# A change to a kernel

A Trainium2 kernel in Tile for eight cores. Each change is traced through the code before it is run; then its result is given, and at the end why.

## The inputs

From the reference program:

~~~python
D_MODEL = 1024
BATCH = 1
SEQ = 256
DEPTH = 1
SSD_EXPAND = 2
SSD_INNER = SSD_EXPAND * D_MODEL
SSD_HEAD_DIM = 64
SSD_HEADS = SSD_INNER // SSD_HEAD_DIM
SSD_GROUPS = 4
SSD_STATE = 128
SSD_CONV = 4
SSD_CHUNK = 128
XBC_WIDTH = SSD_INNER + 2 * SSD_GROUPS * SSD_STATE
DIFF_HEADS = 8
DIFF_HEAD_DIM = D_MODEL // (2 * DIFF_HEADS)
DIFF_V_DIM = 2 * DIFF_HEAD_DIM
DIFF_WIDTH = DIFF_HEADS * DIFF_V_DIM
Q_BLOCK = 128
REL_BUCKETS = 32
REL_MAX_DIST = 128
MEM_LEN = 256
MEM_HEADS = 4
MEM_HEAD_DIM = D_MODEL // MEM_HEADS
N_EXPERTS = 64
TOP_K = 8
N_EXPERT_GROUPS = 8
TOP_GROUPS = 4
EXPERT_FF = 256
SHARED_FF = 256
ROUTED_SCALE = 2.5
DN_ALPHA = (2.0 * DEPTH) ** 0.25
DN_BETA = (8.0 * DEPTH) ** -0.25
NORM_EPS = 1e-5
IN_WIDTH = SSD_INNER + XBC_WIDTH + SSD_HEADS + 3 * DIFF_WIDTH + 2 * D_MODEL
kernel_name = "hybrid_ssd_diffattn_moe_deepnorm"
~~~

The reference program's inputs, by name, type and shape, before any split over the cores:

~~~text
x: bfloat16 [1, 256, 1024]
mem: bfloat16 [1, 256, 1024]
w_in: bfloat16 [1, 1024, 10272]
conv_w: bfloat16 [1, 4, 3072]
conv_b: bfloat16 [1, 3072]
dt_bias: bfloat16 [1, 32]
a_log: bfloat16 [1, 32]
d_skip: bfloat16 [1, 32]
ssd_norm_g: bfloat16 [1, 2048]
lambda_q1: bfloat16 [1, 64]
lambda_k1: bfloat16 [1, 64]
lambda_q2: bfloat16 [1, 64]
lambda_k2: bfloat16 [1, 64]
subln_g: bfloat16 [1, 128]
rel_bias: bfloat16 [32, 8]
w_ssd_br: bfloat16 [1, 2048, 1024]
w_diff_br: bfloat16 [1, 1024, 1024]
w_mix_out: bfloat16 [1, 1024, 1024]
ln1_g: bfloat16 [1, 1024]
ln1_b: bfloat16 [1, 1024]
w_cq: bfloat16 [1, 1024, 1024]
w_ckv: bfloat16 [1, 1024, 2048]
w_co: bfloat16 [1, 1024, 1024]
ln2_g: bfloat16 [1, 1024]
ln2_b: bfloat16 [1, 1024]
w_router: bfloat16 [1, 1024, 64]
router_bias: bfloat16 [1, 64]
w_exp_gu: bfloat16 [1, 64, 1024, 512]
w_exp_down: bfloat16 [1, 64, 256, 1024]
w_sh_gu: bfloat16 [1, 1024, 512]
w_sh_down: bfloat16 [1, 256, 1024]
ln3_g: bfloat16 [1, 1024]
ln3_b: bfloat16 [1, 1024]
~~~

## The kernel

This version passes the check below. Parts that the changes do not touch are left out, as marked.

~~~python
import math
import numpy as np
import ml_dtypes
import concourse.bass as bass
from concourse import mybir
from concourse.kernels.custom_comms import mesh
BF = mybir.dt.bfloat16
FH = mybir.dt.float16
F32 = mybir.dt.float32
AF = mybir.ActivationFunctionType
OP = mybir.AluOpType
AX = mybir.AxisListType
G = [list(range(8))]
ALPHA = 2.0 ** 0.25
EPS = 1e-5
LAM_INIT = 0.8 - 0.6 * math.exp(0.0)
NEG = -1e30
CAP = 64
DEPTH = 6
def input_shard_spec():
    A = ("core_a", "core_b", "hbm")
    return {
        "dt_bias": (None, A),
        "a_log": (None, A),
        "d_skip": (None, A),
        "w_ssd_br": (None, None, A),
        "w_diff_br": (None, None, A),
        "w_mix_out": (None, A, None),
        "w_cq": (None, "hbm", ("core_a", "core_b")),
        "w_co": (None, ("core_a", "core_b"), "hbm"),
        "w_exp_gu": (None, A, None, None),
        "w_exp_down": (None, A, None, None),
        "w_sh_down": (None, A, None),
    }
def _consts():
    i = np.arange(128)
    ident = np.eye(128)
    tri = (i[:, None] <= i[None, :]).astype(np.float32)
    tris = (i[:, None] < i[None, :]).astype(np.float32)
    neg = np.where(i[None, :] < i[:, None], NEG, 0.0)
    ones = np.ones((128, 128))
    rowsel = (i[None, :] // 32 == i[:, None]).astype(np.float32)
    cb = np.concatenate([ident, tri, tris, neg, ones, rowsel], axis=1).astype(ml_dtypes.bfloat16)
    lnm = (i[:, None] % 32 == i[None, :] % 32).astype(np.float32) / 1024.0
    cf = np.concatenate([lnm, np.tile(np.arange(64, dtype=np.float32) - 1e4, (128, 1))], axis=1).astype(np.float32)
    r = np.arange(512)
    rr = np.where(r < 256, r, r - 512)
    dist = 128 - rr
    d = np.maximum(dist, 1).astype(np.float32)
    large = 16 + (np.log(d / np.float32(16)) / np.float32(math.log(8.0)) * np.float32(16)).astype(np.int32)
    large = np.minimum(large, 31)
    bk = np.where(dist < 0, 32, np.where(dist < 16, np.maximum(dist, 0), large))
    oh = (np.arange(33)[:, None] == bk[None, :]).astype(ml_dtypes.bfloat16)
    return cb, cf, oh
def kernel(tc, ins, outs):
    nc = tc.nc
    te, ve, se, ge, sy = nc.tensor, nc.vector, nc.scalar, nc.gpsimd, nc.sync
    pid = nc.sync.partition_id()
    grp = nc.sync.snap(pid // 2)
# ... lines 60 to 63 left out
    tz_d = nc.dram_tensor("toepl_scr", [128 * 512], BF)
    from contextlib import ExitStack
    with tc.sbuf_pool(name="sb", bufs=1) as P, tc.psum_pool(name="ps", bufs=8) as PP:
        cnt = [0]
        early = ExitStack()
        E = early.enter_context(tc.tile_pool(name="early", bufs=1))
        pools = [E]
        def ps(shape, dt=F32):
            cnt[0] += 1
            return PP.tile(shape, dt, name=f"ps{cnt[0]}", tag="ps")
        def sb(shape, dt, name, keep=False, tag=None):
            return (P if keep else pools[0]).tile(shape, dt, name=name, **({"tag": tag} if tag else {}))
        def mm(out, lhsT, rhs, start=True, stop=True, **kw):
            te.matmul(out, lhsT, rhs, start=start, stop=stop, skip_group_check=True, **kw)
        nosync = mybir.DependencyInfo(mybir.DependencyClass.NoSync, mybir.DependencyReason.DATA)
        sync = mybir.DependencyInfo(mybir.DependencyClass.Sync, mybir.DependencyReason.DATA)
        acts = {"group": [], "pre": None}
        def paced(dma, inst):
            tc.add_manual_dep(dma.ins, inst.ins.name, sync, reason="dma pacing")
        def act(out, in_, func, **kw):
            i_ = se.activation(out, in_, func, **kw)
            if func not in (AF.Square, AF.Copy, AF.Identity):
                if acts["pre"] is not None:
                    tc.add_manual_dep(i_.ins, acts["pre"].ins.name, nosync, reason="table set")
                acts["group"].append(i_)
            return i_
        def table_set(name):
            p_ = se.preload_act_table_set(name)
            for g_ in acts["group"]:
                tc.add_manual_dep(p_.ins, g_.ins.name, nosync, reason="table set")
            if acts["pre"] is not None:
                tc.add_manual_dep(p_.ins, acts["pre"].ins.name, nosync, reason="table set")
            acts["group"], acts["pre"] = [], p_
        def silu_set():
            table_set("silu_and_others")
        def exp_set():
            table_set("natural_log_exp_and_others")
        def tanh_set():
            table_set("exp_and_others")
        def warm(n):
            pw = ps([128, 128])
            for _ in range(n):
                mm(pw[:], ident, ident)
        def coll(out, in_, stream, **kw):
            mesh.tile_mesh_einops_device(tc, out, in_, replica_groups=G, stream=stream, **kw)
        def load(t, src):
            return sy.dma_start(out=t, in_=src)
        def pload(t, src):
            return ge.dma_start(out=t, in_=src)
        exp_set()
        win = ins["w_in"][0].rearrange("(k p) e -> p k e", p=128)
        cbt = sb([128, 768], BF, "cbt", keep=True)
        load(cbt[:, 0:128], cb_d[:, 0:128])
        ident, tri, tris, negm, ones, rowsel = [cbt[:, i * 128:(i + 1) * 128] for i in range(6)]
        identh = sb([128, 128], FH, "identh", keep=True)
        ve.tensor_copy(identh[:], ident)
        x_sb = sb([128, 2, 1024], BF, "x_sb", tag="xm")
        xsrc = ins["x"][0].rearrange("(t p) d -> p t d", p=128)
# ... lines 122 to 124 left out
        wdt = sb([128, 8, 4], BF, "wdt")
        load(wdt[:], win[:, :, bass.ds(pid * 4 + 5120, 4)])
        def sload(t, src):
            return se.dma_start(out=t, in_=src)
        apid = nc.scalar.partition_id()
        agrp = nc.scalar.snap(apid // 2)
        rb = sb([1, 8 + 256 + 64 + 4], BF, "rb", keep=True)
        sload(rb[:, 0:4], ins["dt_bias"][:, :])
        sload(rb[:, 4:8], ins["a_log"][:, :])
        cw = sb([5, 4, 128], BF, "cw")
        sload(cw[0:4, 0:2, :], ins["conv_w"][0][:, bass.ds(apid * 256, 256)].rearrange("k (n c) -> k n c", c=128))
        sload(cw[4:5, 0:2, :], ins["conv_b"][:, bass.ds(apid * 256, 256)].rearrange("k (n c) -> k n c", c=128))
        sload(cw[0:4, 2:4, :], ins["conv_w"][0][:, 2048:3072].rearrange("k (n g c) -> k g n c", n=2, c=128)[:, bass.ds(agrp, 1)].rearrange("k g n c -> k (g n) c"))
        sload(cw[4:5, 2:4, :], ins["conv_b"][:, 2048:3072].rearrange("k (n g c) -> k g n c", n=2, c=128)[:, bass.ds(agrp, 1)].rearrange("k g n c -> k (g n) c"))
        relx = sb([33, 1], BF, "relx")
        ve.memset(relx[32:33, :], NEG)
        sload(relx[0:32, :], ins["rel_bias"][:, bass.ds(apid, 1)])
        oht = sb([33, 512], BF, "oht")
        sload(oht[:], oh_d[:, :])
        gpid = nc.gpsimd.partition_id()
        pr = sb([3, 128], BF, "pr")
        pload(pr[0:2, :], ins["ssd_norm_g"][0, bass.ds(gpid * 256, 256)].rearrange("(k p) -> k p", p=128))
        pload(pr[2:3, :], ins["subln_g"][:, :])
        pload(rb[:, 328:332], ins["d_skip"][:, :])
        for n, nm in enumerate(("lambda_q1", "lambda_k1", "lambda_q2", "lambda_k2")):
            pload(rb[:, 8 + n * 64:72 + n * 64], ins[nm][:, :])
        pload(rb[:, 264:328], ins["router_bias"][:, :])
        wxs = sb([128, 8, 256], BF, "wxs")
        wbc = sb([128, 8, 256], BF, "wbc")
        load(wbc[:, :, 0:128], win[:, :, bass.ds(grp * 128 + 4096, 128)])
        load(wbc[:, :, 128:256], win[:, :, bass.ds(grp * 128 + 4608, 128)])
        load(wxs[:], win[:, :, bass.ds(pid * 256 + 2048, 256)])
        wqkv = sb([128, 3, 8, 128], BF, "wqkv")
        wz = sb([128, 8, 256], BF, "wz")
        for n in range(3):
            if n == 2:
                load(wz[:], win[:, :, bass.ds(pid * 256, 256)])
            load(wqkv[:, n], win[:, :, bass.ds(pid * 128 + 5152 + 1024 * n, 128)])
        mhalf = sb([128, 2], F32, "mhalf")
        ve.memset(mhalf[:], -0.5)
        epst = sb([128, 1], F32, "epst", keep=True)
        ve.memset(epst[:], EPS)
        def rsqrt(out, in_, scale, name):
            t_ = sb(list(in_.shape), F32, name)
            act(t_[:], in_, AF.Ln, bias=epst[:], scale=scale)
            act(out, t_[:], AF.Exp, scale=-0.5)
        def transposed(src, name, engs, tag=None, dt=BF):
            dst = sb([128, 8, 256], dt, name, tag=tag)
            for t in range(2):
                for hk in range(2):
                    pt = ps([128, 4, 128], dt)
                    for k in range(4):
                        kk = hk * 4 + k
                        te.transpose(pt[:, k, :], src(t, kk), ident if dt == BF else identh)
                    o = dst[:, hk * 4:hk * 4 + 4, t * 128:(t + 1) * 128]
                    if engs[(t * 2 + hk) % len(engs)] == "s":
                        se.copy(o, pt[:])
                    else:
                        ve.tensor_copy(o, pt[:])
            return dst
# ... lines 185 to 189 left out
        p1 = ps([128, 8])
        mm(p1[:], ones[0:1, :], rb[:, 0:8])
        prb0 = sb([128, 8], F32, "prb0")
        ve.tensor_copy(prb0[:], p1[:])
# ... lines 194 to 236 left out
        for c in range(2):
# ... lines 238 to 242 left out
            L = sb([128, 4, 128], FH, f"L{c}")
# ... lines 244 to 253 left out
        def conv(n):
            pc = ps([128, 256])
            for tp in range(4):
                mm(pc[:], dg[:, n, tp, :], upad[:, n, tp:tp + 256], tp == 0, tp == 3)
            act(cv[:, n, :], pc[:], AF.Silu, bias=cwc[:, n, 4:5])
# ... lines 259 to 269 left out
        p3 = ps([128, 512])
        mm(p3[:], relx[:, 0:1].to_broadcast([33, 128]), oht[:])
        ext = sb([128, 512], BF, "ext")
        ve.tensor_scalar_mul(ext[:], p3[:], 8.0)
        p1b = ps([128, 324])
        mm(p1b[:], ones[0:1, :], rb[:, 8:332])
        prb = sb([128, 324], F32, "prb", keep=True)
        ve.tensor_copy(prb[:], p1b[:])
        p2b = ps([128, 4], BF)
        te.transpose(p2b[:, 0:3], pr[:], ident[0:3, 0:3])
        prc = sb([128, 3], F32, "prc")
        ve.tensor_scalar_mul(prc[:], p2b[:, 0:3], 0.25)
        lsum = sb([128, 2], F32, "lsum")
        lpr = sb([128, 2, 64], F32, "lpr")
        lq = prb[:, 0:256].rearrange("p (a b c) -> p a b c", a=2, b=2)
        ve.tensor_tensor(lpr[:], lq[:, :, 0, :], lq[:, :, 1, :], op=OP.mult)
        ve.reduce_sum(lsum[:], lpr[:], axis=AX.X)
        sg8 = sb([128, 1], F32, "sg8")
        ve.tensor_scalar_mul(sg8[:], prc[:, 2:3], 2.0 * (1.0 - LAM_INIT))
# ... lines 289 to 292 left out
        wg = sb([128, 8, 256], BF, "wg")
        load(wg[:, :, 128:256], win[:, :, bass.ds(pid * 128 + 9248, 128)])
        load(wg[:, :, 0:128], win[:, :, bass.ds(pid * 128 + 8224, 128)])
        tz = sb([128, 256], BF, "tz")
        load(tz[:], bass.AP(tz_d, 0, [[511, 128], [1, 256]]))
        mem_sb = sb([128, 2, 1024], BF, "mem_sb", tag="xm")
        load(mem_sb[:], ins["mem"][0].rearrange("(t p) d -> p t d", p=128))
        wk = sb([128, 8, 256], BF, "wk")
        wv = sb([128, 8, 256], BF, "wv")
        ckv = ins["w_ckv"][0].rearrange("(k p) e -> p k e", p=128)
        load(wk[:], ckv[:, :, bass.ds(grp * 256, 256)])
        wcq = sb([128, 4, 256], BF, "wcq")
        load(wcq[:], ins["w_cq"][0].rearrange("(k p) e -> p k e", p=128))
        load(wv[:], ckv[:, :, bass.ds(grp * 256 + 1024, 256)])
        wco = sb([128, 2, 512], BF, "wco")
        load(wco[:], ins["w_co"][0].rearrange("(k p) e -> p k e", p=128))
        wdb = sb([128, 8, 128], BF, "wdb")
        load(wdb[:], ins["w_diff_br"][0].rearrange("(p k) e -> p k e", k=8))
        wsb = sb([128, 16, 128], BF, "wsb")
        load(wsb[:].rearrange("p (r j) e -> p r (j e)", j=2), ins["w_ssd_br"][0].rearrange("(r p j) e -> p r (j e)", p=128, j=2))
        wgu, wdn = [], []
        def alloc_expert(e, keep):
            wgu.append(sb([128, 8, 512], BF, f"wgu{e}", keep=keep))
            wdn.append(sb([128, 2, 1024], BF, f"wdn{e}", keep=keep))
        pieces = []
        def piece(t, src, inst):
            d_ = load(t, src)
            if inst is not None:
                paced(d_, inst)
            if len(pieces) >= DEPTH:
                paced(d_, pieces[-DEPTH])
            pieces.append(d_)
        def load_gu(e, inst=None):
            gsrc = ins["w_exp_gu"][0, e].rearrange("(k p) f -> p k f", p=128)
            for hh in range(8):
                piece(wgu[e][:, hh, :], gsrc[:, hh, :], inst)
        def load_dn(e, inst=None):
            dsrc = ins["w_exp_down"][0, e].rearrange("(k p) f -> p k f", p=128)
            for hh in range(4):
                piece(wdn[e][:, hh // 2, (hh % 2) * 512:(hh % 2) * 512 + 512], dsrc[:, hh // 2, (hh % 2) * 512:(hh % 2) * 512 + 512], inst)
        for e in range(3):
            alloc_expert(e, True)
        xo = sb([128, 256], BF, "xo", keep=True)
        for q in range(4):
            for t in range(2):
                pload(xo[q * 32 + t * 16:q * 32 + t * 16 + 16, :],
                      ins["x"][0][bass.ds(gpid * 16 + t * 128, 16), q * 256:(q + 1) * 256])
        lnp = sb([4, 6, 256], BF, "lnp", keep=True)
        for n, nm in enumerate(("ln1_g", "ln1_b", "ln2_g", "ln2_b", "ln3_g", "ln3_b")):
            pload(lnp[:, n, :], ins[nm][0].rearrange("(q c) -> q c", q=4))
        pbt = ps([128, 128], FH)
        te.transpose(pbt[:], cv[:, 2, 0:128], identh)
        Btok = sb([128, 128], FH, "Btok")
        ve.tensor_copy(Btok[:], pbt[:])
        CE = sb([128, 4, 128], BF, "CE")
        ve.tensor_tensor(CE[:], ea[:], cv[:, 3, 128:256].unsqueeze(1).to_broadcast([128, 4, 128]), op=OP.mult)
        Ms = []
        for c in range(2):
            pcb = ps([128, 128])
            mm(pcb[:], cv[:, 2, c * 128:(c + 1) * 128], cv[:, 3, c * 128:(c + 1) * 128])
            cbs = sb([128, 128], BF, f"cbs{c}")
            se.copy(cbs[:], pcb[:])
            M = sb([128, 4, 128], BF, f"M{c}")
            ve.tensor_tensor(M[:], Ls[c][:], cbs[:].unsqueeze(1).to_broadcast([128, 4, 128]), op=OP.mult)
            Ms.append(M)
        pxt = ps([128, 2, 256], FH)
        for c in range(2):
            for n in range(2):
                te.transpose(pxt[:, c, n * 128:(n + 1) * 128], cv[:, n, c * 128:(c + 1) * 128], identh)
        X = sb([128, 2, 4, 64], FH, "X")
        Xd = sb([128, 4, 64], FH, "Xd")
        ve.tensor_tensor(Xd[:], pxt[:, 0, :].rearrange("p (h d) -> p h d", h=4),
                         dco[:].unsqueeze(2).to_broadcast([128, 4, 64]), op=OP.mult)
        for c in range(2):
            ve.tensor_tensor(X[:, c], pxt[:, c, :].rearrange("p (h d) -> p h d", h=4),
                             dtt[:, c * 4:c * 4 + 4].unsqueeze(2).to_broadcast([128, 4, 64]), op=OP.mult)
        pst = ps([128, 256])
        mm(pst[:], Btok[:], Xd[:].rearrange("p h d -> p (h d)"))
# ... lines 371 to 384 left out
        OT = sb([128, 256], FH, "OT")
# ... lines 386 to 393 left out
        with tc.manual_schedule(engines={mybir.EngineType.PE}):
# ... lines 395 to 429 left out
            for i in (1, 0):
# ... lines 431 to 441 left out
                At[i] = sb([128, 2, 128], FH, f"At{i}")
                se.copy(At[i][:, 0:i + 1, :], pat[:, 0:i + 1, :])
            Ys = sb([128, 2, 256], BF, "Ys")
            Yu = sb([128, 2, 256], BF, "Yu")
            yf = sb([128, 2, 256], F32, "yf")
            ysq = sb([128, 2, 256], BF, "ysq")
            for n in range(2):
                ve.scalar_tensor_tensor(yf[:, n, :], cv[:, n, :], dcol[:, n:n + 1], py[:, n, :], op0=OP.mult, op1=OP.add)
                ve.tensor_tensor(Yu[:, n, :], yf[:, n, :], sz[:, n, :], op=OP.mult)
                act(ysq[:, n, :], Yu[:, n, :], AF.Square)
                ys_i = ve.tensor_scalar_mul(Ys[:, n, :], Yu[:, n, :], prc[:, n:n + 1])
            memT = transposed(lambda t, k: mem_sb[:, t, k * 128:(k + 1) * 128], "memT", "sv", "dg")
            kT = sb([128, 2, 256], BF, "kT")
            vT = sb([128, 2, 256], BF, "vT")
            Ag = sb([128, 8, 1024], BF, "Ag", keep=True)
            Bg = sb([128, 8, 1024], BF, "Bg", keep=True)
            wqT = sb([128, 2, 512], BF, "wqT")
            for n in range(2):
                pw = ps([128, 4, 128], BF)
                for k in range(4):
                    te.transpose(pw[:, k, :], wcq[:, k, n * 128:(n + 1) * 128], ident)
                se.copy(wqT[:, n, :], pw[:].rearrange("p k d -> p (k d)"))
            def kv(dst, w, ns=(0, 1)):
                for n in ns:
                    pk = ps([128, 256])
                    for k in range(8):
                        mm(pk[:], w[:, k, n * 128:(n + 1) * 128], memT[:, k, :], k == 0, k == 7)
                    ve.tensor_copy(dst[:, n, :], pk[:])
            for i in (1, 0):
                po = ps([128, 128])
                for kb in range(i + 1):
                    mm(po[:], At[i][:, kb, :], vt[:, kb, :], kb == 0, kb == i)
                o1[i] = sb([128, 128], F32, f"o1{i}")
                ve.tensor_scalar_mul(o1[i][:], po[:], rs[i][:, 0:1])
                osq = sb([128, 128], F32, f"osq{i}")
                act(osq[:], o1[i][:], AF.Square, accum_out=os_[:, i:i + 1])
            ve.tensor_scalar(os_[:], os_[:], 1.0 / 128, EPS, op0=OP.mult, op1=OP.add)
            ge.tensor_tensor(os_[:], os_[:], mhalf[:], op=OP.pow)
            def lload(t, src):
                paced(load(t, src), ys_i)
            wmx = sb([128, 1024], BF, "wmx", keep=True)
            lload(wmx[:], ins["w_mix_out"][0])
            cft = sb([128, 192], F32, "cft", keep=True)
            lload(cft[:], cf_d[:, :])
            lnm, iota = cft[:, 0:128], cft[:, 128:192]
            wrt = sb([128, 8, 64], BF, "wrt", keep=True)
            lload(wrt[:].rearrange("p (q j) e -> p q (j e)", j=2), ins["w_router"][0].rearrange("(q p j) e -> p q (j e)", p=128, j=2))
            wsg = sb([128, 8, 2, 32], BF, "wsg", keep=True)
            shg = ins["w_sh_gu"][0].rearrange("(k p) e -> p k e", p=128)
            lload(wsg[:, :, 0, :], shg[:, :, bass.ds(pid * 32, 32)])
            lload(wsg[:, :, 1, :], shg[:, :, bass.ds(pid * 32 + 256, 32)])
            wsd = sb([32, 1024], BF, "wsd", keep=True)
            lload(wsd[:], ins["w_sh_down"][0])
            pss = ps([128, 2])
            for t in range(2):
                for n in range(2):
                    mm(pss[:, t:t + 1], ysq[:, n, t * 128:(t + 1) * 128], ones[:, 0:1], n == 0, n == 1)
            ssq = sb([128, 2], F32, "ssq")
            ve.tensor_copy(ssq[:], pss[:])
            SQ = sb([128, 8, 2], F32, "SQ")
# ... lines 502 to 507 left out
            def gate(w):
                pgt = ps([128, 256])
                for k in range(8):
                    mm(pgt[:], wg[:, k, w * 128:(w + 1) * 128], xT[:, k, :], k == 0, k == 7)
                act(gt[:, w, :], pgt[:], AF.Tanh, scale=0.5)
            gate(0)
            for i in (1, 0):
                o2 = sb([128, 128], FH, f"o2{i}")
                ve.tensor_scalar_mul(o2[:], o1[i][:], os_[:, i:i + 1])
                pot = ps([128, 128], FH)
                te.transpose(pot[:], o2[:], identh)
                ot_i = ve.tensor_scalar_mul(OT[:, i * 128:(i + 1) * 128], pot[:], sg8[:])
            Og = sb([128, 8, 256], FH, "Og")
            coll(Og[:], OT[:], "o", repeat="R (a k) f -> S (R a) k f", sizes={"k": 8})
# ... lines 522 to 556 left out
            m2 = sb([128, 256], FH, "m2")
            ve.scalar_tensor_tensor(m2[:], gt[:, 1, :], 1.0, pdT[:], op0=OP.add, op1=OP.mult)
            ve.scalar_tensor_tensor(m1[:], gt[:, 0, :], 1.0, psT[:], op0=OP.add, op1=OP.mult)
            mT = sb([128, 256], FH, "mT")
            ve.tensor_tensor(mT[:], m1[:], m2[:], op=OP.add)
            rsS = sb([128, 8, 256], FH, "rsS", keep=True)
            rsR = sb([128, 8, 256], FH, "rsR", keep=True)
            rsv = rsS[:].rearrange("p (q t) c -> p q t c", t=2)
            RSP = "R (S a) m c -> S (m a) R c"
            for hh in range(2):
                for t in range(2):
                    pm = ps([128, 512])
                    mm(pm[:], mT[:, t * 128:(t + 1) * 128], wmx[:, hh * 512:(hh + 1) * 512])
                    o = rsv[:, hh * 2:hh * 2 + 2, t, :]
                    i_ = pm[:].rearrange("p (q c) -> p q c", q=2)
                    if t == 0:
                        rs_i = ve.tensor_copy(o, i_)
                    else:
                        se.copy(o, i_)
                coll(rsR[hh * 64:hh * 64 + 64], rsS[:, hh * 4:hh * 4 + 4], f"r{hh}", rearrange=RSP, sizes={"a": 16})
        kv(vT, wv)
        Bs = sb([128, 2, 512], BF, "Bs")
        for kb in range(2):
            pB = ps([128, 512])
            for n in range(2):
                mm(pB[:], vT[:, n, kb * 128:(kb + 1) * 128], wco[:, n, :], n == 0, n == 1)
            se.copy(Bs[:, kb, :], pB[:])
        coll(Bg[:], Bs[:].rearrange("p k c -> p (k c)"), "b", repeat="R p f -> S p R f")
        lpb = sb([128, 6, 256], F32, "lpb", keep=True)
        for n in range(3):
            pl_ = ps([128, 512])
            mm(pl_[:], rowsel[0:4, :], lnp[:, 2 * n:2 * n + 2, :].rearrange("q n c -> q (n c)"))
            se.copy(lpb[:, 2 * n:2 * n + 2, :].rearrange("p n c -> p (n c)"), pl_[:])
        early.close()
        late = ExitStack()
        pools[0] = late.enter_context(tc.tile_pool(name="late", bufs=1, reuse_waits="tile"))
        for e in range(3, 8):
            alloc_expert(e, False)
        load_gu(0, rs_i)
        load_gu(1, rs_i)
        load_dn(0)
        load_dn(1)
        load_gu(2)
        load_gu(3)
        load_dn(2)
        load_dn(3)
        load_gu(4)
        load_gu(5)
        load_dn(4)
        load_dn(5)
# ... lines 607 to 610 left out
        def summed(recv, n=8):
            pos = []
            for hh in range(2):
                hs = slice(hh * 64, hh * 64 + 64)
                po = ps([128, 256])
                for r in range(8):
                    mm(po[hs, :], identh[hs, hs], recv[hs, r, :], r == 0, r == 7, tile_position=(hh * 64, hh * 64))
                pos.append((hs, po))
            warm(n)
            return pos
        def layer_norm(res, add_ps, n, name, want_f32=True, dt=FH):
            z = sb([128, 256], F32, f"z{name}")
            s12 = sb([128, 2], F32, f"s12{name}")
            zz = sb([128, 256], F32, f"zz{name}", tag="zz")
            for hs, po in add_ps:
                ve.scalar_tensor_tensor(z[hs, :], res[hs, :], ALPHA, po[hs, :], op0=OP.mult, op1=OP.add, accum_out=s12[hs, 0:1])
            act(zz[:], z[:], AF.Square, accum_out=s12[:, 1:2])
            pst_ = ps([128, 2])
            mm(pst_[:], lnm, s12[:])
            warm(12)
            st = sb([128, 2], F32, f"st{name}")
            ve.tensor_copy(st[:], pst_[:])
            vr = sb([128, 1], F32, f"vr{name}")
            ve.scalar_tensor_tensor(vr[:], st[:, 0:1], st[:, 0:1], st[:, 1:2], op0=OP.mult, op1=OP.subtract)
            rsqrt(vr[:], vr[:], -1.0, f"vl{name}")
            ve.scalar_tensor_tensor(z[:], z[:], st[:, 0:1], lpb[:, 2 * n, :], op0=OP.subtract, op1=OP.mult)
            zb = sb([128, 256], dt, f"zb{name}")
            zb_i = ve.scalar_tensor_tensor(zb[:], z[:], vr[:], lpb[:, 2 * n + 1, :], op0=OP.mult, op1=OP.add)
            if want_f32:
                ve.scalar_tensor_tensor(z[:], z[:], vr[:], lpb[:, 2 * n + 1, :], op0=OP.mult, op1=OP.add)
            return z, zb, zb_i
        def own_T(zb, name, paired=False):
            pt = ps([128, 2, 128], FH)
            for j in range(2):
                te.transpose(pt[:, j, :], zb[:, j:256:2] if paired else zb[:, j * 128:(j + 1) * 128], identh)
            t_ = sb([128, 2, 128], FH, f"oT{name}")
            ve.tensor_copy(t_[:], pt[:])
            return t_
# ... lines 649 to 665 left out
        PT = own_T(pmb, "p")
        pat_ = ps([128, 256])
        for kb in range(2):
            for h in range(4):
                for q in range(4):
                    mm(pat_[q * 32:(q + 1) * 32, :], PT[:, kb, h * 32:(h + 1) * 32],
                       Bg[:, 2 * h + q // 2, kb * 512 + (q % 2) * 256:kb * 512 + (q % 2) * 256 + 256],
                       kb == 0 and h == 0, kb == 1 and h == 3, tile_position=(0, 32 * q))
        x2, x2b, x2_i = layer_norm(x1, [(slice(0, 128), pat_)], 1, "b")
        X2 = sb([128, 8, 256], FH, "X2")
        coll(X2[:], x2b[:], "r", repeat="R (m a) c -> S (R a) m c", sizes={"a": 16})
# ... lines 677 to 682 left out
        silu_set()
        act(sc[:], prt[:], AF.Tanh, scale=0.5)
        ve.tensor_scalar(sc[:], sc[:], 0.5, 0.5, op0=OP.mult, op1=OP.add)
        ch = sb([32, 64], F32, "ch")
        ve.tensor_tensor(ch[:], sc[:], prb[0:32, 256:320], op=OP.add)
        t8 = sb([32, 8, 8], F32, "t8")
        for g in range(8):
            ve.max(t8[:, g, :], ch[:, g * 8:(g + 1) * 8])
        gs = sb([32, 8], F32, "gs")
        ve.tensor_tensor(gs[:], t8[:, :, 0], t8[:, :, 1], op=OP.add)
        g8 = sb([32, 8], F32, "g8")
        ve.max(g8[:], gs[:])
        pen = sb([32, 8], F32, "pen")
        ve.tensor_scalar(pen[:], gs[:], g8[:, 3:4], 1.0, op0=OP.is_ge, op1=OP.subtract)
        mc = sb([32, 8, 8], F32, "mc")
        ve.scalar_tensor_tensor(mc[:], pen[:].unsqueeze(2).to_broadcast([32, 8, 8]), 1e30,
                                ch[:].rearrange("p (g e) -> p g e", g=8), op0=OP.mult, op1=OP.add)
        e8 = sb([32, 8], F32, "e8")
        mcf = mc[:].rearrange("p g e -> p (g e)")
        ve.max(e8[:], mcf)
        wt = sb([32, 64], F32, "wt")
        ws = sb([32, 1], F32, "ws")
        ve.scalar_tensor_tensor(wt[:], mcf, e8[:, 7:8], sc[:], op0=OP.is_ge, op1=OP.mult, accum_out=ws[:])
        ve.reciprocal(ws[:], ws[:])
        gb = sb([32, 64], BF, "gb")
        gb_i = ve.tensor_scalar(gb[:], wt[:], ws[:], 2.5, op0=OP.mult, op1=OP.mult)
        GA = sb([128, 2, 8], BF, "GA")
        coll(GA[:], gb[:], "g", rearrange="R (t a) (S e) -> S (R a) t e", sizes={"a": 16, "e": 8})
        X2v = lambda t, k: X2[:, (k // 2) * 2 + t, (k % 2) * 128:(k % 2) * 128 + 128]
        xaT = transposed(X2v, "xaT", "s", None, FH)
        accs = {}
        def shared_gu():
            psh = ps([32, 2, 256])
            for gu in range(2):
                for k in range(8):
                    mm(psh[:, gu, :], wsg[:, k, gu, :], xaT[:, k, :], k == 0, k == 7)
            shs = sb([32, 256], BF, "shs")
            act(shs[:], psh[:, 0, :], AF.Silu)
            shh = sb([32, 256], BF, "shh")
            ve.tensor_tensor(shh[:], shs[:], psh[:, 1, :], op=OP.mult)
            return shh
        shh = shared_gu()
        msk = sb([128, 2, 8], BF, "msk")
        ve.tensor_scalar(msk[:], GA[:], 0.0, None, op0=OP.is_gt)
        prk = ps([128, 2, 8])
        mm(prk[:, 0, :], tris, msk[:, 0, :], True, True)
        mm(prk[:, 1, :], tris, msk[:, 1, :], True, False)
        mm(prk[:, 1, :], ones, msk[:, 0, :], False, True)
        rk = sb([128, 2, 8], F32, "rk")
        ve.scalar_tensor_tensor(rk[:], msk[:], -1e4, prk[:], op0=OP.mult, op1=OP.add)
        OH = sb([128, 2, 8, CAP], BF, "OH")
        xg = sb([128, 8, 8 * CAP], FH, "xg")
        def onehot(hf):
            es = slice(hf * 4, hf * 4 + 4)
            for t in range(2):
                ve.tensor_tensor(OH[:, t, es, :], iota.unsqueeze(1).to_broadcast([128, 4, CAP]),
                                 rk[:, t, es].unsqueeze(2).to_broadcast([128, 4, CAP]), op=OP.is_equal)
        def gather(hf):
            es = slice(hf * 4, hf * 4 + 4)
            cs = slice(hf * 256, hf * 256 + 256)
            for k2 in range(4):
                pgx = ps([128, 2, 256])
                for kk in range(2):
                    for t in range(2):
                        mm(pgx[:, kk, :], X2v(t, 2 * k2 + kk), OH[:, t, es, :].rearrange("p e s -> p (e s)"), t == 0, t == 1)
                if k2 % 2:
                    se.copy(xg[:, 2 * k2:2 * k2 + 2, cs], pgx[:])
                else:
                    ve.tensor_copy(xg[:, 2 * k2:2 * k2 + 2, cs], pgx[:])
        OHT = sb([128, 4, 2, 128], BF, "OHT")
        gsl = sb([128, 4], F32, "gsl")
        def onehot_T():
            for pr_ in range(4):
                pot = ps([128, 2, 128], BF)
                for t in range(2):
                    te.transpose(pot[:, t, :], OH[:, t, 2 * pr_:2 * pr_ + 2, :].rearrange("p e s -> p (e s)"), ident)
                ve.tensor_copy(OHT[:, pr_], pot[:])
            pgs = ps([128, 32])
            for pr_ in range(4):
                for t in range(2):
                    mm(pgs[:, pr_ * 8:pr_ * 8 + 8], OH[:, t, 2 * pr_:2 * pr_ + 2, :].rearrange("p e s -> p (e s)"), GA[:, t, :], t == 0, t == 1)
            ve.tensor_copy(gsl[0:64, :], pgs[0:64, 0:31:10])
            ve.tensor_copy(gsl[64:128, :], pgs[64:128, 1:32:10])
        def shared_down(shh):
            for t in range(2):
                for hh in range(2):
                    accs[t, hh] = ps([128, 512])
                    mm(accs[t, hh][:], shh[:, t * 128:(t + 1) * 128], wsd[:, hh * 512:(hh + 1) * 512], True, False)
        def gate_up(pr_):
            pgu = ps([128, 2, 4, 64])
            for e in range(2):
                ex = 2 * pr_ + e
                for mt in range(4):
                    for k in range(8):
                        mm(pgu[:, e, mt, :], wgu[ex][:, k, mt * 128:(mt + 1) * 128], xg[:, k, ex * 64:(ex + 1) * 64], k == 0, k == 7)
            sl = sb([128, 2, 2, 64], BF, f"sl{pr_}")
            act(sl[:], pgu[:, :, 0:2, :], AF.Silu)
            hT = sb([128, 2, 2, 64], BF, f"hT{pr_}")
            ve.tensor_tensor(hT[:], sl[:], pgu[:, :, 2:4, :], op=OP.mult)
            return hT
        def down(pr_, hT):
            ysl = sb([128, 1024], BF, f"ysl{pr_}", tag=f"ysl{pr_ % 2}")
            for hh in range(2):
                pdn = ps([128, 512])
                for e in range(2):
                    for k in range(2):
                        mm(pdn[e * 64:(e + 1) * 64, :], hT[:, e, k, :], wdn[2 * pr_ + e][:, k, hh * 512:(hh + 1) * 512],
                           k == 0, k == 1, tile_position=(0, 64 * e))
                o = ysl[:, hh * 512:(hh + 1) * 512]
                if hh == 0:
                    ve.tensor_scalar_mul(o, pdn[:], gsl[:, pr_:pr_ + 1])
                else:
                    act(o, pdn[:], AF.Copy, scale=gsl[:, pr_:pr_ + 1])
            return ysl
        def scatter(pr_, ysl):
            for hh in range(2):
                for t in range(2):
                    mm(accs[t, hh][:], OHT[:, pr_, t, :], ysl[:, hh * 512:(hh + 1) * 512], False, pr_ == 3)
        onehot(0)
        shared_down(shh)
        gather(0)
        onehot(1)
        h0 = gate_up(0)
        gather(1)
        onehot_T()
        h1 = gate_up(1)
        y0 = down(0, h0)
        h2 = gate_up(2)
        scatter(0, y0)
        y1 = down(1, h1)
        h3 = gate_up(3)
        scatter(1, y1)
        y2 = down(2, h2)
        scatter(2, y2)
        y3 = down(3, h3)
        exp_set()
        scatter(3, y3)
        msS = sb([128, 8, 256], FH, "msS")
        msR = sb([128, 8, 256], FH, "msR")
        msv = msS[:].rearrange("p (q t) c -> p q t c", t=2)
        for hh in range(2):
            for t in range(2):
                o = msv[:, hh * 2:hh * 2 + 2, t, :]
                i_ = accs[t, hh][:].rearrange("p (q c) -> p q c", q=2)
                if t == 0:
                    ve.tensor_copy(o, i_)
                else:
                    se.copy(o, i_)
            coll(msR[hh * 64:hh * 64 + 64], msS[:, hh * 4:hh * 4 + 4], f"m{hh}", rearrange=RSP, sizes={"a": 16})
        warm(40)
        x3, x3b, _ = layer_norm(x2, summed(msR), 2, "c", False, BF)
        for hh in range(2):
            XO = sb([128, 4, 256], BF, f"XO{hh}")
            coll(XO[:], x3b[hh * 64:hh * 64 + 64], f"x{hh}", repeat="R (m a) c -> S (R a) m c", sizes={"a": 16})
            xov = XO[:].rearrange("p (q t) c -> p q t c", t=2)
            for t in range(2):
                sy.dma_start(out=outs[0][0][t * 128:(t + 1) * 128, hh * 512:hh * 512 + 512].rearrange("p (q c) -> p q c", q=2), in_=xov[:, :, t, :])
        late.close()
~~~

## The check

Each version is built for the chip and then run in the instruction-level simulator with its race detector on. The run must end, and the outputs must be finite and agree with the reference within bounds. A version can fail by a data race, a semaphore race, a deadlock, NaN or inf, wrong values, a read of memory that it has not written, or a refusal by the build. The simulator fills memory that was never written with NaN and refuses most reads of bytes that still belong to an earlier tile. Tile gives a tile its slot at its first write; tiles of one tag take their slots in the order in which the code first writes them, while other ready work may be reordered; a deadlock over slots is found when the kernel is built.

## Change 1, to the kernel above

~~~diff
--- before.py
+++ after.py
@@ -17,6 +17,7 @@
 NEG = -1e30
 CAP = 64
 DEPTH = 6
+NKEEP = 3
 def input_shard_spec():
     A = ("core_a", "core_b", "hbm")
     return {
@@ -42,7 +43,7 @@
     rowsel = (i[None, :] // 32 == i[:, None]).astype(np.float32)
     cb = np.concatenate([ident, tri, tris, neg, ones, rowsel], axis=1).astype(ml_dtypes.bfloat16)
     lnm = (i[:, None] % 32 == i[None, :] % 32).astype(np.float32) / 1024.0
-    cf = np.concatenate([lnm, np.tile(np.arange(64, dtype=np.float32) - 1e4, (128, 1))], axis=1).astype(np.float32)
+    cf = lnm.astype(np.float32)
     r = np.arange(512)
     rr = np.where(r < 256, r, r - 512)
     dist = 128 - rr
@@ -149,6 +150,12 @@
         for n, nm in enumerate(("lambda_q1", "lambda_k1", "lambda_q2", "lambda_k2")):
             pload(rb[:, 8 + n * 64:72 + n * 64], ins[nm][:, :])
         pload(rb[:, 264:328], ins["router_bias"][:, :])
+        iota = sb([128, 256], BF, "iota", keep=True)
+        ge.iota(iota[:], [[1, 256]], base=-256, channel_multiplier=0, allow_small_or_imprecise_dtypes=True)
+        thr = sb([8, 3], F32, "thr", keep=True)
+        ge.iota(thr[:], [[64, 3]], base=CAP, channel_multiplier=0, allow_small_or_imprecise_dtypes=True)
+        jrow = sb([1, 24], F32, "jrow", keep=True)
+        ge.iota(jrow[:], [[1, 24]], base=0, channel_multiplier=0, allow_small_or_imprecise_dtypes=True)
         wxs = sb([128, 8, 256], BF, "wxs")
         wbc = sb([128, 8, 256], BF, "wbc")
         load(wbc[:, :, 0:128], win[:, :, bass.ds(grp * 128 + 4096, 128)])
@@ -310,10 +317,13 @@
         load(wdb[:], ins["w_diff_br"][0].rearrange("(p k) e -> p k e", k=8))
         wsb = sb([128, 16, 128], BF, "wsb")
         load(wsb[:].rearrange("p (r j) e -> p r (j e)", j=2), ins["w_ssd_br"][0].rearrange("(r p j) e -> p r (j e)", p=128, j=2))
-        wgu, wdn = [], []
-        def alloc_expert(e, keep):
-            wgu.append(sb([128, 8, 512], BF, f"wgu{e}", keep=keep))
-            wdn.append(sb([128, 2, 1024], BF, f"wdn{e}", keep=keep))
+        wgu, wdn, wgt, wdt_ = [], [], [], []
+        def alloc_experts(n, keep):
+            i_ = len(wgt)
+            wgt.append(sb([128, n, 8, 512], BF, f"wgu{i_}", keep=keep))
+            wdt_.append(sb([128, n, 2, 1024], BF, f"wdn{i_}", keep=keep))
+            wgu.extend(wgt[-1][:, e] for e in range(n))
+            wdn.extend(wdt_[-1][:, e] for e in range(n))
         pieces = []
         def piece(t, src, inst):
             d_ = load(t, src)
@@ -330,8 +340,7 @@
             dsrc = ins["w_exp_down"][0, e].rearrange("(k p) f -> p k f", p=128)
             for hh in range(4):
                 piece(wdn[e][:, hh // 2, (hh % 2) * 512:(hh % 2) * 512 + 512], dsrc[:, hh // 2, (hh % 2) * 512:(hh % 2) * 512 + 512], inst)
-        for e in range(3):
-            alloc_expert(e, True)
+        alloc_experts(NKEEP, True)
         xo = sb([128, 256], BF, "xo", keep=True)
         for q in range(4):
             for t in range(2):
@@ -481,9 +490,9 @@
                 paced(load(t, src), ys_i)
             wmx = sb([128, 1024], BF, "wmx", keep=True)
             lload(wmx[:], ins["w_mix_out"][0])
-            cft = sb([128, 192], F32, "cft", keep=True)
+            cft = sb([128, 128], F32, "cft", keep=True)
             lload(cft[:], cf_d[:, :])
-            lnm, iota = cft[:, 0:128], cft[:, 128:192]
+            lnm = cft[:]
             wrt = sb([128, 8, 64], BF, "wrt", keep=True)
             lload(wrt[:].rearrange("p (q j) e -> p q (j e)", j=2), ins["w_router"][0].rearrange("(q p j) e -> p q (j e)", p=128, j=2))
             wsg = sb([128, 8, 2, 32], BF, "wsg", keep=True)
@@ -590,8 +599,7 @@
         early.close()
         late = ExitStack()
         pools[0] = late.enter_context(tc.tile_pool(name="late", bufs=1, reuse_waits="tile"))
-        for e in range(3, 8):
-            alloc_expert(e, False)
+        alloc_experts(8 - NKEEP, False)
         load_gu(0, rs_i)
         load_gu(1, rs_i)
         load_dn(0)
@@ -728,14 +736,14 @@
         mm(prk[:, 0, :], tris, msk[:, 0, :], True, True)
         mm(prk[:, 1, :], tris, msk[:, 1, :], True, False)
         mm(prk[:, 1, :], ones, msk[:, 0, :], False, True)
-        rk = sb([128, 2, 8], F32, "rk")
-        ve.scalar_tensor_tensor(rk[:], msk[:], -1e4, prk[:], op0=OP.mult, op1=OP.add)
+        rk = sb([128, 2, 8], BF, "rk")
+        ve.scalar_tensor_tensor(rk[:], msk[:], -256.0, prk[:], op0=OP.mult, op1=OP.add)
         OH = sb([128, 2, 8, CAP], BF, "OH")
         xg = sb([128, 8, 8 * CAP], FH, "xg")
         def onehot(hf):
             es = slice(hf * 4, hf * 4 + 4)
             for t in range(2):
-                ve.tensor_tensor(OH[:, t, es, :], iota.unsqueeze(1).to_broadcast([128, 4, CAP]),
+                ve.tensor_tensor(OH[:, t, es, :], iota[:, 0:CAP].unsqueeze(1).to_broadcast([128, 4, CAP]),
                                  rk[:, t, es].unsqueeze(2).to_broadcast([128, 4, CAP]), op=OP.is_equal)
         def gather(hf):
             es = slice(hf * 4, hf * 4 + 4)
@@ -768,6 +776,92 @@
                 for hh in range(2):
                     accs[t, hh] = ps([128, 512])
                     mm(accs[t, hh][:], shh[:, t * 128:(t + 1) * 128], wsd[:, hh * 512:(hh + 1) * 512], True, False)
+        tab = sb([1, 56], mybir.dt.int32, "tab")
+        def spill_table():
+            pct = ps([8, 4])
+            for t in range(2):
+                mm(pct[:, 0:1], msk[:, t, :], ones[:, 0:1], t == 0, t == 1)
+            cnt_ = sb([8, 1], F32, "cnt_")
+            ve.tensor_copy(cnt_[:], pct[:, 0:1])
+            nbs = sb([8, 3], F32, "nbs")
+            nb = sb([8, 1], F32, "nb")
+            ve.tensor_scalar(nbs[:], thr[:], cnt_[:], None, op0=OP.is_lt)
+            ve.reduce_sum(nb[:], nbs[:], axis=AX.X)
+            nbb = sb([8, 1], BF, "nbb")
+            ve.tensor_copy(nbb[:], nb[:])
+            pcm = ps([1, 8])
+            mm(pcm[:], nbb[:], tri[0:8, 0:8])
+            cum = sb([1, 8], F32, "cum")
+            ve.tensor_copy(cum[:], pcm[:])
+            ve.tensor_copy(tab[:, 48:56], cum[:])
+            le = sb([1, 24, 8], F32, "le")
+            cumb = cum[:].unsqueeze(1).to_broadcast([1, 24, 8])
+            ve.tensor_tensor(le[:], cumb, jrow[:].unsqueeze(2).to_broadcast([1, 24, 8]), op=OP.is_le)
+            red = sb([1, 2, 24], F32, "red")
+            ve.reduce_sum(red[:, 0, :], le[:], axis=AX.X)
+            ve.tensor_tensor(le[:], le[:], cumb, op=OP.mult)
+            ve.reduce_max(red[:, 1, :], le[:], axis=AX.X)
+            ve.tensor_copy(tab[:, 0:24], red[:, 0, :])
+            ve.tensor_tensor(tab[:, 24:48], jrow[:], red[:, 1, :], op=OP.subtract)
+        EPE, EDV, EAC = mybir.EngineType.PE, mybir.EngineType.DVE, mybir.EngineType.Activation
+        def spill_block(grp_, j, nm):
+            lo, n = (0, NKEEP) if grp_ == 0 else (NKEEP, 8 - NKEEP)
+            er = nc.values_load(tab[0:1, bass.ds(j, 1)], engines=[EPE, EDV], min_val=lo, max_val=lo + n - 1)
+            br = nc.values_load(tab[0:1, bass.ds(j + 24, 1)], engines=[EDV], min_val=0, max_val=2)
+            el = er - lo
+            rks = sb([128, 2], BF, f"rks{nm}")
+            ve.tensor_copy(rks[:].unsqueeze(2), rk[:, :, bass.ds(er, 1)])
+            oh = sb([128, 2, 64], BF, f"oh{nm}")
+            ve.tensor_tensor(oh[:], iota[:, bass.ds(br * 64 + CAP, 64)].unsqueeze(1).to_broadcast([128, 2, 64]),
+                             rks[:].unsqueeze(2).to_broadcast([128, 2, 64]), op=OP.is_equal)
+            xs_ = sb([128, 8, 64], FH, f"xs{nm}")
+            pgx = ps([128, 8, 64])
+            for k in range(8):
+                for t in range(2):
+                    mm(pgx[:, k, :], X2v(t, k), oh[:, t, :], t == 0, t == 1)
+            ve.tensor_copy(xs_[:, 0:4, :], pgx[:, 0:4, :])
+            se.copy(xs_[:, 4:8, :], pgx[:, 4:8, :])
+            pot = ps([64, 2, 128], BF)
+            for t in range(2):
+                te.transpose(pot[:, t, :], oh[:, t, :], ident)
+            oht_ = sb([64, 2, 128], BF, f"oht{nm}")
+            se.copy(oht_[:], pot[:])
+            pgs = ps([64, 8])
+            for t in range(2):
+                mm(pgs[:], oh[:, t, :], GA[:, t, :], t == 0, t == 1)
+            gss = sb([64, 1], F32, f"gss{nm}")
+            ve.tensor_copy(gss[:], pgs[:, bass.ds(er, 1)])
+            pgu = ps([128, 4, 64])
+            for mt in range(4):
+                for k in range(8):
+                    mm(pgu[:, mt, :], wgt[grp_][:, bass.ds(el, 1), k, mt * 128:(mt + 1) * 128].rearrange("p o c -> p (o c)"),
+                       xs_[:, k, :], k == 0, k == 7)
+            sl = sb([128, 2, 64], BF, f"ssl{nm}")
+            act(sl[:], pgu[:, 0:2, :], AF.Silu)
+            hT = sb([128, 2, 64], BF, f"shT{nm}")
+            ve.tensor_tensor(hT[:], sl[:], pgu[:, 2:4, :], op=OP.mult)
+            ysl = sb([64, 1024], BF, f"sys{nm}")
+            for hh in range(2):
+                hs = slice(hh * 512, (hh + 1) * 512)
+                pdn = ps([64, 512])
+                for k in range(2):
+                    mm(pdn[:], hT[:, k, :], wdt_[grp_][:, bass.ds(el, 1), k, hs].rearrange("p o c -> p (o c)"), k == 0, k == 1)
+                if hh == 0:
+                    ve.tensor_scalar_mul(ysl[:, hs], pdn[:], gss[:])
+                else:
+                    act(ysl[:, hs], pdn[:], AF.Copy, scale=gss[:])
+                for t in range(2):
+                    mm(accs[t, hh][:], oht_[:, t, :], ysl[:, hs], False, False)
+        def spill(grp_):
+            if grp_ == 0:
+                lo = 0
+            else:
+                lo = nc.values_load(tab[0:1, 48 + NKEEP - 1:48 + NKEEP], min_val=0, max_val=24)
+            c_ = 48 + (NKEEP - 1 if grp_ == 0 else 7)
+            hi = nc.values_load(tab[0:1, c_:c_ + 1], min_val=0, max_val=24)
+            with tc.If(hi > lo):
+                with tc.For_i(lo, hi, 1) as j:
+                    spill_block(grp_, j, grp_)
         def gate_up(pr_):
             pgu = ps([128, 2, 4, 64])
             for e in range(2):
@@ -806,6 +900,7 @@
         gather(1)
         onehot_T()
         h1 = gate_up(1)
+        spill_table()
         y0 = down(0, h0)
         h2 = gate_up(2)
         scatter(0, y0)
@@ -813,6 +908,8 @@
         h3 = gate_up(3)
         scatter(1, y1)
         y2 = down(2, h2)
+        spill(0)
+        spill(1)
         scatter(2, y2)
         y3 = down(3, h3)
         exp_set()
~~~

### Trace

1. Hunks in order.
 - `NKEEP = 3`: a constant.
 - `cf` loses its 64 iota columns.
 - `iota` [128,256] BF, `thr` [8,3] F32 and `jrow` [1,24] F32 are new keep tiles in `P`, written by GpSimd.
 - `alloc_experts` replaces one tile per expert by one `wgu` and one `wdn` tile per group (3 kept, 5 late).
 - `cft` shrinks to [128,128].
 - `rk` becomes BF with offset -256, and `onehot` reads `iota[:, 0:CAP]`.
 - `spill_table` is new: `tab` plus small tiles, and PSUM `pct` and `pcm` under tag "ps".
 - `spill_block` and `spill` are new: seven SBUF tiles per group, six "ps" tiles per trip, register indices, `tc.If` and `tc.For_i`, and writes to `accs`.
 - Calls: `spill_table()` after `h1`, `spill(0)` and `spill(1)` after `y2`.

2. Are the ranks exact in bf16? `ge.iota(iota[:], [[1, 256]], base=-256` gives -256 to -1, all integers of magnitude at most 256, so exact. `rk` is `msk*-256 + prk` with exclusive ranks. A chosen token of rank 0 gives -256, rank 63 gives -193, rank 255 gives -1. An unchosen token gives 0 to 255, never negative, so it matches no column. `iota[:, 0:CAP]` covers -256 to -193, the same ranks 0 to 63 as before. The values hold.

3. Does anything still read the dropped columns of `cf`? `lnm = cft[:]` is 128 wide and the load copies `cf_d[:, :]` into 128 columns. How `cf_d` is declared is left out. The name `iota` is now bound earlier to a whole tile, and its one old reader is `onehot`, changed accordingly.

4. Expert views. `wgu.extend(wgt[-1][:, e] for e in range(n))` gives experts 0 to 2 from the first tile and 3 to 7 from the second. `wgu[e][:, hh, :]` is then [128,512], as before. `wdt_` does not overwrite `wdt`. Bytes of each group: 3·12288 = 36864 and 5·12288 = 61440, equal to the old sums.

5. Table arithmetic. `thr` is 64, 128, 192. For counts (70, 20, 130, 0, 0, 0, 0, 65), `nbs` gives nb = (1,0,2,0,0,0,0,1). `tri[0:8, 0:8]` is one where row ≤ column, so `cum` = (1,1,3,3,3,3,3,4).
 - j=0: no cum ≤ 0, expert 0, start 0, block 0.
 - j=1: two entries ≤ 1, expert 2, start 1, block 0.
 - j=2: expert 2, block 1.
 - j=3: seven entries ≤ 3, expert 7, start 3, block 0.
 `spill(0)` runs 0 to cum[2]=3 and `spill(1)` runs 3 to cum[7]=4. The last possible `iota` slice starts at 2·64+64 = 192 and ends at 256, inside the tile. The indices are right.

6. Operands of `spill_block`. `el = er - lo` lies in 0 to 2 or 0 to 4. The stationary slice is [128,128] and moving `xs_[:, k, :]` is [128,64]. `pgx` is 8·64 fp32 = 2048 bytes, one bank; `pdn` is one bank too. `gss` reads PSUM `pgs` on VectorE, which may read it. GpSimd touches only SBUF. The `oht_` and `ysl` operands both start at partition 0 with 64 rows, and the output is [128,512].

7. Can the extra accumulation lose `accs`? `shared_down` issues `True, False` on all 512 columns and 128 partitions of each `accs` bank. The spill uses `False, False`. The Trainium skill's PSUM page says that a matmul without first_mm adds where the bit is set and that only first_mm clears it. The four `accs` tiles own their banks, so the `start=True` matmuls of `pgx` and `pgu` clear other banks. The sums survive, and `scatter(3, y3)` still ends the group.

8. PSUM slots. Four of eight are held by `accs` until the end. At `spill(0)`, `pgu` of pair 3 and `pdn` of pair 2 have readers placed earlier in the code. The block's tiles are each read within the block. No cycle shows here.

9. Space. Do the new tiles fit? `pools[0]` is the "late" pool with `bufs=1`, where every distinct name with no shared tag holds its own slot, so the per-group names `xs0`, `xs1` and the rest do not share. Sums are per partition, with small tiles padded to 32 bytes.
 - Keep, after: cbt 1536, identh 256, rb 672, epst 32, prb 1312, experts 36864, xo 512, lnp 3072, Ag and Bg 32768, wmx 2048, cft 512, wrt 1024, wsg 1024, wsd 2048, rsS and rsR 8192, lpb 6144, iota 512, thr 32, jrow 96. Total 98656.
 - Late, old printed tiles, large: experts 61440; `zb`, `z` and `zz` for norms b and c 1024+2048+1024 = 4096; oTp 512; X2 4096; xaT 4096; shs and shh 1024; OH 2048; xg 8192; OHT 2048; sl 2048; hT 2048; ysl 4096; msS and msR 8192; XO 4096. Total 108032.
 - Late, old small: ch, t8, mc, wt 1024; gb 128; gs, g8, pen, e8, ws 160; GA, msk, rk, gsl 128; norm scalars for two norms 256. Total 1696.
 - Old late, printed: 109728.

10. New late tiles. Each group: xs 1024, oh 256, oht 512, ssl 256, shT 256, sys 2048, rks and gss 64, so 4416; two groups make 8832. Table: tab 224, le 768, red 192, and cnt_, nbs, nb, nbb, cum 160, so 1344. Added: 10176. Tiles of one partition, such as `le`, still reserve their bytes on all 128.

11. Sum after: 98656 + 109728 + 10176 = 218560 bytes. The Trainium skill's SBUF page gives 224 KiB active less 16 KiB of DMA-descriptor scratch, about 208 KiB, or 212992 bytes. The excess is 5568 bytes, before any left-out tile: `sc` and the first layer norm's tiles behind `x1` are also live in this pool, which can only raise it.

12. Is that total consistent with the version that passes? Before: 98656 - 640 + 256 = 98272, plus 109728 + 32 for the F32 `rk`, is 208032. That leaves 4960 bytes for `x1`'s norm (about 1.7 KB), `sc`, and the cross-attention tiles, which is plausible. The old layout was therefore already close to full, and growth of about 10.5 KB does not fit in 4960. `early.close()` has already returned the early bytes, and `late.close()` comes only at the end, so nothing else frees room.

13. Remaining places, briefly. `spill(0)` passes a plain 0 as `lo`; `values_load` gives registers to the engines. Weights of the groups are loaded before the loops and are read under a register index.

14. Weighing. The arithmetic, indices and PSUM accumulation hold. The late pool plus the keep pool exceed the usable partition on every schedule, whatever the routing, and this is met while the kernel is built. The doubt is whether the builder's exact limit is the quoted one. The forecast is a refusal for lack of SBUF space.

Verdict before the run: the build refuses it (chance of passing: 24 in 100).

### Result

The version was refused by the build.

~~~text
ValueError: Not enough space for pool "late" with 121.53125 kb per partition, max_allocated=0 in MemoryType.SB. There was 111.5 kb per partition left
Pool allocated at kernel.py:677
~~~

## Trying a fix

Step 11 found this fault: the kept tiles plus pool "late" exceed a partition. The message makes the shortfall exact: "late" needs 121.53125 kb, 111.5 kb remain, so a repair must free 10272 bytes. Sharing slots among straight-line tiles whose lifetimes do not overlap supplies this without touching the spill.

~~~diff
--- before.py
+++ after.py
@@ -718,5 +718,5 @@
         coll(GA[:], gb[:], "g", rearrange="R (t a) (S e) -> S (R a) t e", sizes={"a": 16, "e": 8})
         X2v = lambda t, k: X2[:, (k // 2) * 2 + t, (k % 2) * 128:(k % 2) * 128 + 128]
-        xaT = transposed(X2v, "xaT", "s", None, FH)
+        xaT = transposed(X2v, "xaT", "s", "xg", FH)
         accs = {}
         def shared_gu():
@@ -740,5 +740,5 @@
         ve.scalar_tensor_tensor(rk[:], msk[:], -256.0, prk[:], op0=OP.mult, op1=OP.add)
         OH = sb([128, 2, 8, CAP], BF, "OH")
-        xg = sb([128, 8, 8 * CAP], FH, "xg")
+        xg = sb([128, 8, 8 * CAP], FH, "xg", tag="xg")
         def onehot(hf):
             es = slice(hf * 4, hf * 4 + 4)
@@ -870,7 +870,7 @@
                     for k in range(8):
                         mm(pgu[:, e, mt, :], wgu[ex][:, k, mt * 128:(mt + 1) * 128], xg[:, k, ex * 64:(ex + 1) * 64], k == 0, k == 7)
-            sl = sb([128, 2, 2, 64], BF, f"sl{pr_}")
+            sl = sb([128, 2, 2, 64], BF, f"sl{pr_}", tag="sl")
             act(sl[:], pgu[:, :, 0:2, :], AF.Silu)
-            hT = sb([128, 2, 2, 64], BF, f"hT{pr_}")
+            hT = sb([128, 2, 2, 64], BF, f"hT{pr_}", tag=f"hT{pr_ % 2}")
             ve.tensor_tensor(hT[:], sl[:], pgu[:, :, 2:4, :], op=OP.mult)
             return hT
@@ -915,5 +915,5 @@
         exp_set()
         scatter(3, y3)
-        msS = sb([128, 8, 256], FH, "msS")
+        msS = sb([128, 8, 256], FH, "msS", tag="xg")
         msR = sb([128, 8, 256], FH, "msR")
         msv = msS[:].rearrange("p (q t) c -> p q t c", t=2)
~~~

Putting xaT, xg and msS in one 8192-byte slot saves 8192 bytes; one sl slot saves 1536 and two hT slots save 1024. The 10752 bytes leave 480 spare. Each next tile is first written after the earlier one's last reader in code, so no slot cycle shows. The greater risk is a second fault in the newly reached If, For_i and register-indexed spill, including manual table-set dependencies that cross the loop. Chance of passing: 60 in 100.

The patched version passed the check.

The run confirms that the layout now fits and that the order around the shared slots passes. Nothing printed shows whether an expert drew more than 64 tokens in the run, so the body of the spill loop may not have been executed. It was not run on a chip, and no run tested a hunk alone. The patch cures the fault by asking for 10752 bytes less. Its shared slots add waits: `hT` of pair 2 waits for `down(0)`, and each `sl` for the previous pair's product. With the "xg" sharing kept, one tag per spill tile over both groups would save 4416 bytes, also enough for the space, though no run tried it.

## Why change 1 failed

The deciding rule is the builder's space check, together with the code's `bufs=1`: a tile with its own name and no shared tag takes its own slot until the pool closes. The new tiles add 10528 bytes net over both pools, 4416 of them for the second group's copy of the spill block. Before the change only the smaller tile set protected these lines, and it left 256 bytes free.

On a chip. The build refuses this version, so no program exists and nothing reaches a chip.

The trace in hindsight. The forecast of the trace was right. Steps 9 to 12 decided it, by noticing that the names per group do not share and adding up the partition.

Step 1 is false in "seven SBUF tiles per group": there are eight, `rks`, `oh`, `xs`, `oht`, `gss`, `ssl`, `shT` and `sys`. Step 10 sums all eight. Step 7 goes too far in saying that only first_mm clears the bits: the same page of the Trainium skill says that a transpose of 1- or 2-byte elements clears its bank's bits as well. The bf16 `pot` transposes write a bank of their own, so `accs` is not touched.

The 5568 bytes of step 11 were a stated lower bound, 4704 below the true shortfall. Of these, 4544 lie in the late pool and 160 outside it, which the printed tiles do not show. Step 12's 4960 was room for exactly such tiles.

Step 13 leans on left-out lines for the last expert loads. The refusal settles the doubt of step 14 over the builder's limit, and the patched version's pass shows that the spill builds and that the check met no second fault on the path that the inputs took.

To carry over. When a change adds tiles with names of their own to a pool with `bufs=1`, add up all of them, with every copy of a block that is built once per group, and compare the sum with the room the passing kernel has left, counting kept tiles as well.
